# A change to a kernel

A Trainium2 kernel in Tile. Each change is traced through the code before it is run; then its result is given, and at the end why.

## The inputs

From the reference program:

~~~python
D_MODEL = 1024
BATCH = 1
SEQ = 1024
DEPTH = 2
N_A = DEPTH // 2
N_B = DEPTH - N_A
N_META = 16
A_EXPAND = 128
A_HEADS = D_MODEL // A_EXPAND
A_DV = D_MODEL // A_HEADS
A_CHUNK = 64
B_HEADS = 16
B_HDIM = D_MODEL // B_HEADS
Q_BLOCK = 128
FG_BIAS_INIT = 2.0
D_FF = ((8 * D_MODEL // 3 + 63) // 64) * 64
CONV_W = 3
EPS = 1e-6
kernel_name = "yoco_hgrn2_fox_hybrid"
_drawn_inputs = setup_inputs
def setup_inputs(seed: int = 0) -> dict:
    key = jax.random.key(seed)
    ks = jax.random.split(key, 16)
    D = D_MODEL
    def nrm(k, shape, scale):
        return jax.random.normal(k, shape, jnp.float32) * scale
    return {
        "x": nrm(ks[0], (BATCH, SEQ, D), 1.0),
        "meta_tokens": nrm(ks[1], (N_META, D), 1.0),
        "norm_gains": 1.0 + nrm(ks[2], (DEPTH, 4, D), 0.05),
        "a_w_in": nrm(ks[3], (N_A, D, 4 * D), D ** -0.5),
        "a_lb_logits": nrm(ks[4], (N_A + 1, D), 0.1),
        "a_head_norm": 1.0 + nrm(ks[5], (N_A, D), 0.05),
        "a_w_out": nrm(ks[6], (N_A, D, D), D ** -0.5),
        "kv_norm": 1.0 + nrm(ks[7], (D,), 0.05),
        "kv_w": nrm(ks[8], (D, 2 * D + B_HEADS), D ** -0.5),
        "fg_b": FG_BIAS_INIT + nrm(ks[9], (B_HEADS,), 0.1),
        "b_w_q": nrm(ks[10], (N_B, D, D), D ** -0.5),
        "b_w_out": nrm(ks[11], (N_B, D, D), D ** -0.5),
        "ffn_w_up": nrm(ks[12], (DEPTH, D, 2 * D_FF), D ** -0.5),
        "ffn_conv": nrm(ks[13], (DEPTH, CONV_W, 2 * D_FF), CONV_W ** -0.5),
        "ffn_w_down": nrm(ks[14], (DEPTH, D_FF, D), D_FF ** -0.5),
    }
def setup_inputs(seed=0):
    import zlib
    import numpy as np
    out = dict(_drawn_inputs(seed))
    spreads = {}
    factors = {}
    for name, (base, spread) in spreads.items():
        noise = np.random.default_rng([zlib.crc32(name.encode()), seed]).standard_normal(out[name].shape)
        drawn = base * np.exp(spread * noise) if base else spread * noise
        out[name] = __import__('jax').numpy.asarray(drawn.astype(out[name].dtype))
    for name, factor in factors.items():
        out[name] = (out[name] * factor).astype(out[name].dtype)
    return out
~~~

## The kernel

This version passes the check below. Lines that stand in the diff are not repeated here, as marked.

~~~python
from contextlib import ExitStack
import concourse.bass as bass
import concourse.tile as tile
from concourse import mybir
from concourse.masks import make_identity
from concourse._compat import with_exitstack
F32 = mybir.dt.float32
F32R = mybir.dt.float32r
BF16 = mybir.dt.bfloat16
I8 = mybir.dt.int8
U32 = mybir.dt.uint32
AF = mybir.ActivationFunctionType
ALU = mybir.AluOpType
AX = mybir.AxisListType
PSUM = bass.MemoryType.PSUM
P = 128
D = 1024
KT = D // P
NMETA = 16
SEQ = 1024
T = NMETA + SEQ
HEADS = 8
CH = 64
NPAIR = SEQ // (2 * CH)
DFF = 2752
FT = (DFF + P - 1) // P
EPS = 1e-6
BLK_A = [(0, 348), (348, 346), (694, 346)]
BLK_B = [(14, 342), (356, 342), (698, 342)]
# ... lines 30 to 36 stand in the diff
              kv_w, fg_b, w_q, w_ob, w_up, convw, w_dn, out, dbg=None, stage=99):
    nc = tc.nc
    A, V, G, PE = nc.scalar, nc.vector, nc.gpsimd, nc.tensor
    cst = ctx.enter_context(tc.tile_pool(name="cst", bufs=1))
    ar = ctx.enter_context(tc.tile_pool(name="ar", bufs=1))
    sm = ctx.enter_context(tc.tile_pool(name="sm", bufs=1))
    ps = ctx.enter_context(tc.tile_pool(name="ps", bufs=1, space=PSUM))
    cnt = [0]
    def nm(s):
        cnt[0] += 1
        return f"{s}_{cnt[0]}"
    def unit(i, name, dt=F32):
        return ar.tile([P, T], dt, tag=f"u{i}", name=nm(name))
# ... lines 50 to 56 stand in the diff
    make_identity(nc, ident)
    ones = cst.tile([P, P], F32, name="ones")
    V.memset(ones, 1.0 / D)
    eps = cst.tile([P, 1], F32, name="eps")
    V.memset(eps, EPS)
    gsb = cst.tile([P, 9, KT], F32, name="gsb")
    nc.sync.dma_start(gsb, gains)
    hg = cst.tile([P, KT], F32, name="hg")
    nc.sync.dma_start(hg, head_g)
    lb2 = cst.tile([P, 2, KT], F32, name="lb2")
    nc.sync.dma_start(lb2, lbl)
    cw = cst.tile([P, 2, 2 * FT - 1, 3], F32, name="cw")
    nc.sync.dma_start(cw, convw)
    lmx = cst.tile([P, KT], F32, name="lmx")
    V.tensor_max(lmx, lb2[:, 0], lb2[:, 1])
    for j in range(2):
        V.tensor_sub(lb2[:, j], lb2[:, j], lmx)
    A.activation(lb2, lb2, AF.Exp)
    V.tensor_add(lmx, lb2[:, 0], lb2[:, 1])
    V.reciprocal(lmx, lmx)
    V.tensor_mul(lmx, lb2[:, 0], lmx)
    fa = cst.tile([P, KT], F32, name="fa")
    V.tensor_scalar(fa, lmx, -0.5, 0.5, ALU.mult, ALU.add)
    nfa = cst.tile([P, KT], F32, name="nfa")
    V.tensor_scalar(nfa, fa, -1.0, None, ALU.mult)
    fb = cst.tile([P, KT], F32, name="fb")
    V.tensor_add(fb, fa, lmx)
    def split(hi, lo, src):
        A.copy(hi, src)
        V.tensor_sub(lo, src, f(hi))
    class Weights:
        def __init__(self, raws, slots):
            self.raws, self.slots, self.r, self.s = raws, slots, 0, 0
        def load(self, parts, name):
            raw = unit(self.raws[self.r % len(self.raws)], "raw")
            self.r += 1
            a, b = self.slots[self.s % len(self.slots)]
            self.s += 1
            wh = unit(a, name + "h", F32R)
            wl = unit(b, name + "l", F32R)
            for dst, src in parts(raw):
                nc.sync.dma_start(dst, src)
            return raw, wh, wl
        def cols(self, w, c0s, gain=None, name="w"):
            n = P // len(c0s)
            r3 = lambda raw: raw[:, :D].rearrange("p (k c) -> p k c", c=P)
            raw, wh, wl = self.load(
                lambda raw: [(r3(raw)[:, :, i * n:(i + 1) * n], w[:, c0:c0 + n].rearrange("(k p) c -> p k c", p=P))
# ... lines 105 to 115 stand in the diff
        for j, ((wh, wl), (xh, xl)) in enumerate(pairs):
            PE.matmul(pt, wh, xh[:, sl], start=(j == 0), stop=False)
            PE.matmul(pt, wh, xl[:, sl], start=False, stop=False)
            PE.matmul(pt, wl, xh[:, sl], start=False, stop=(j == n - 1))
    def proj(w, x, blocks, tag="pj"):
        for t0, n in blocks:
            pt = psum(tag)[:, :n]
# ... lines 123 to 133 stand in the diff
    def sumsq(acc, src):
        if acc is None:
            acc = tmp(src.shape[-1], "acc")
            A.activation(acc, src, AF.Square)
# ... lines 138 to 169 stand in the diff
            nc.sync.dma_start(dv[:, kt, sl], us[kt][:, sl])
# ... lines 171 to 191 stand in the diff
    V.memset(smask[:, 0:1], 0.0)
    V.memset(smask[:, NMETA:T].rearrange("p (c t) -> p c t", t=CH)[:, :, 0:1], 0.0)
    cmask = cst.tile([P, 4, P], I8, name="cmask")
# ... lines 195 to 203 stand in the diff
    t3 = lambda u: u[:, :D].rearrange("p (j v) -> p j v", v=P)
    pr = lambda j: slice(NMETA + j * P, NMETA + (j + 1) * P)
    def head(h):
        s_u = unit(33, "s")
        lf = unit(34, "lf")
        b_u = unit(35, "b")
        d_u = unit(36, "d")
# ... lines 211 to 224 stand in the diff
        V.tensor_sub(d_u[:, :NMETA], b_u[:, NMETA - 1:NMETA].to_broadcast([P, NMETA]), b_u[:, :NMETA])
        dv = d_u[:, NMETA:].rearrange("p (c t) -> p c t", t=CH)
        bv = b_u[:, NMETA:].rearrange("p (c t) -> p c t", t=CH)
        V.tensor_sub(dv, bv[:, :, CH - 1:CH].to_broadcast([P, 2 * NPAIR, CH]), bv)
        eb = lf
        A.activation(eb, b_u, AF.Exp)
# ... lines 231 to 242 stand in the diff
            pm = psum("g")
            PE.transpose(pm[:NMETA, :P], src[:, :NMETA], ident)
            A.copy(mt[:, j], pm[:NMETA, :P])
            for b4 in range(2):
                pt = psum("g")
                for j4 in range(4):
                    PE.transpose(pt[:, j4 * P:(j4 + 1) * P], src[:, pr(4 * b4 + j4)], ident)
                A.copy(dst[:, 4 * b4:4 * b4 + 4].rearrange("p j v -> p (j v)"), pt)
        decay = sm.tile([P, 2 * NPAIR + 1], F32, tag="decay", name=nm("decay"))
        V.tensor_copy(decay[:, 0:1], eb[:, NMETA - 1:NMETA])
        V.tensor_copy(decay[:, 1:], eb[:, NMETA:].rearrange("p (c t) -> p c t", t=CH)[:, :, CH - 1])
        pm = psum("g")
        PE.matmul(pm[:NMETA, :NMETA], ki[:, :NMETA], qi[:, :NMETA], start=True, stop=True)
        V.memset(am, 0.0)
        V.copy_predicated(am, cmask[:NMETA, 0, :NMETA], pm[:NMETA, :NMETA])
        for b4 in range(2):
            pt = psum("g")
            for j4 in range(4):
                s = pr(4 * b4 + j4)
                PE.matmul(pt[:, j4 * P:(j4 + 1) * P], ki[:, s], qi[:, s], start=True, stop=True)
            V.copy_predicated(at[:, 512 * b4:512 * b4 + 512], cmask.rearrange("p j c -> p (j c)"), pt)
        atv = t3(at)
        pm = psum("g")
        PE.matmul(pm[:, :P], mt[:, 1], mt[:, 0], start=True, stop=True)
        V.tensor_copy(S[:, 0], pm[:, :P])
        pm = psum("g")
        PE.matmul(pm[:NMETA, :P], am, mt[:, 0], start=True, stop=True)
        om = tmp(P, "om")[:NMETA]
        A.copy(om, pm[:NMETA, :P])
        for j in range(NPAIR):
            q4 = j % 4
            if q4 == 0:
                pd = [psum("pd") for _ in range(2)]
                po = psum("po")
            oc = slice(q4 * P, (q4 + 1) * P)
            for c in range(2):
                if 2 * j + c < 15:
                    cs = slice(c * CH, (c + 1) * CH)
                    PE.matmul(pd[c][:, oc], kt_[cs, j], vt[cs, j], start=True, stop=True)
            PE.matmul(po[:, oc], atv[:, j], vt[:, j], start=True, stop=False)
            for c in range(2):
                n = 2 * j + c
                tk = slice(NMETA + n * CH, NMETA + (n + 1) * CH)
                PE.matmul(po[c * CH:(c + 1) * CH, oc], qi[:, tk], S[:, n % 8], start=False, stop=True)
                if n < 15:
                    V.scalar_tensor_tensor(S[:, (n + 1) % 8], S[:, n % 8], decay[:, n + 1:n + 2], pd[c][:, oc],
                                           ALU.mult, ALU.add)
            if q4 == 3:
                A.copy(on[:, j - 3:j + 1].rearrange("p j v -> p (j v)"), po)
        ss = sm.tile([P, NPAIR + 1], F32, tag="ss", name=nm("ss"))
        sq = t3(unit(46, "sq"))
        A.activation(sq, on, AF.Square)
        V.memset(ss, 1.0)
        V.tensor_reduce(ss[:, :NPAIR], sq, AX.X, ALU.add)
        A.activation(sq[:NMETA, 0], om, AF.Square)
        V.tensor_reduce(ss[:NMETA, NPAIR:], sq[:NMETA, 0], AX.X, ALU.add)
        A.activation(ss, ss, AF.Sqrt, scale=1.0 / P, bias=eps)
        V.reciprocal(ss, ss)
        V.tensor_mul(on, on, ss[:, :NPAIR].unsqueeze(2).to_broadcast([P, NPAIR, P]))
        V.tensor_scalar(om, om, ss[:NMETA, NPAIR:], None, ALU.mult)
        o_u[h] = unit(16 + h, f"o{h}")
        def out(pt, sl):
            V.scalar_tensor_tensor(o_u[h][:, sl], pt, hg[:, hs], sg[:, sl], ALU.mult, ALU.mult)
        pm = psum("g")
        PE.transpose(pm[:, :NMETA], om, ident[:NMETA, :NMETA])
        out(pm[:, :NMETA], slice(0, NMETA))
        for b4 in range(2):
            pt = psum("g")
            for j4 in range(4):
                PE.transpose(pt[:, j4 * P:(j4 + 1) * P], on[:, 4 * b4 + j4], ident)
            out(pt, slice(NMETA + 512 * b4, NMETA + 512 * b4 + 512))
    V.tensor_scalar(hg, hg, 0.5, None, ALU.mult)
    for h in range(HEADS):
        head(h)
    if stage == 1:
        return dump(o_u)
    def mixer_out(o, w, blocks, WW, oh, ol, mix, done):
        ou = [None] * KT
        def part(kts):
            ws = {}
            for kt in kts:
                ou[kt] = (unit(oh[kt], f"oh{kt}", F32R), unit(ol[kt], f"ol{kt}", F32R))
                a, b = blocks[0][0], blocks[-1][0] + blocks[-1][1]
                split(ou[kt][0][:, a:b], ou[kt][1][:, a:b], o(kt)[:, a:b])
                ws[kt] = WW.rows(w, kt * P)
            return ws
        ws = part(range(4))
        mx = [None] * KT
        for ot in range(KT):
            mx[ot] = unit(mix[ot], f"mix{ot}")
            for t0, n in blocks:
                pt, sl = psum("pj")[:, :n], slice(t0, t0 + n)
                mm3(pt, [(ws[kt](ot), ou[kt]) for kt in range(4)], sl)
                A.copy(mx[ot][:, sl], pt)
        ws = part(range(4, 8))
        for t0, n in blocks:
            sl = slice(t0, t0 + n)
            acc = None
# ... lines 341 to 348 stand in the diff
    XS = [0, 1, 2, 3, 8, 9, 10, 11, 20, 21, 22, 23, 38, 40, 24, 25]
    XU = {}
    def xunits(kt):
        if kt not in XU:
# ... lines 353 to 415 stand in the diff
                acc = None
                for ot in range(KT):
                    if ci == 0:
                        acc_u[ot] = unit(accu[ot], f"acc{ot}")
                    for b0, bn in ([(t0, n)] if last else blocks):
# ... lines 421 to 441 stand in the diff
            nc.sync.dma_start(t, h_dram[1][kt])
            nc.sync.dma_start(dbg.rearrange("(k p) t -> k p t", p=P)[kt], t)
        return
    y = x2 = [xunits(kt) for kt in range(KT)]
    QT, NQ = 114, 9
    identb = cst.tile([P, QT], BF16, name="identb")
    V.tensor_copy(identb, ident[:, :QT])
    maskb = cst.tile([P, QT], BF16, name="maskb")
    G.memset(maskb, 0.0)
    G.affine_select(maskb, maskb, pattern=[[-1, QT]], compare_op=ALU.is_ge, fill=-1e30, base=0, channel_multiplier=1)
    fgb = cst.tile([BH, 1], F32, name="fgb")
    nc.sync.dma_start(fgb, fg_b)
    wf = unit(13, "wfg", F32R)[:, :KT * 64].rearrange("p (k c) -> p k c", c=64)
    V.memset(wf.bitcast(U32), 0)
    wr = tmp(KT * BH, "wr").rearrange("p (k c) -> p k c", c=BH)
    nc.sync.dma_start(wr, kv_w[:, 2 * D:].rearrange("(k p) c -> p k c", p=P))
    V.tensor_mul(wr, wr, gsb[:, 8].unsqueeze(2).to_broadcast([P, KT, BH]))
    A.copy(wf[:, :, :BH], wr)
    V.tensor_sub(wf[:, :, 32:32 + BH], wr, f(wf[:, :, :BH]))
    z, za, zc = unit(6, "z")[:BH], unit(7, "za")[:BH], unit(12, "zc")[:BH]
    for t0, n in BLK_A:
        pt, sl = psum("pj")[:, :n], slice(t0, t0 + n)
        for kt in range(KT):
            for j in range(2):
# ... lines 466 to 471 stand in the diff
    V.tensor_scalar(z, z, fgb, 0.0, ALU.add, ALU.min)
    V.tensor_sub(za, za, z)
    V.memset(z, 1.0)
# ... lines 475 to 482 stand in the diff
        return slots[(count[key] - 1) % len(slots)]
    def pieces(w):
        k = -(-w // 512)
        b = [2 * round(w * j / k / 2) for j in range(k)] + [w]
        return list(zip(b[:-1], b[1:]))
    def heads(hp):
# ... lines 489 to 502 stand in the diff
            if k4 < 2:
                for k in range(4):
                    PE.transpose(pt[:, k * P:(k + 1) * P], vT[:, (4 * k4 + k) * P:(4 * k4 + k + 1) * P], ident)
                p3 = pt.rearrange("p (k c) -> p k c", c=P)
                for j in range(2):
                    d = vs[j][:, 4 * k4:4 * k4 + 4]
                    A.copy(d[:, :, :HD], p3[:, :, j * HD:(j + 1) * HD])
                    V.tensor_sub(d[:, :, HD:], p3[:, :, j * HD:(j + 1) * HD], f(d[:, :, :HD]))
            else:
                PE.transpose(pt[:NMETA, :P], vT[:, SEQ:], ident)
                for j in range(2):
                    A.copy(tail[:, j, :HD], pt[:NMETA, j * HD:(j + 1) * HD])
# ... lines 515 to 532 stand in the diff
            for i in range(3):
                q0 = g0 + i * QT
                kn = q0 + QT
                L = unit(rot("p", PU), "L")
                c4 = sm.tile([P, 8], F32, tag="c4", name=nm("c4"), bufs=4)[:QT]
                pad = min(T, -(-kn // P) * P)
                if pad > kn:
                    G.memset(L[:QT, kn:pad], 0.0)
                pcs = pieces(kn)
                for x, (a, b) in enumerate(pcs):
                    pt = psum("pd")[:QT, :b - a]
                    lastp = x == len(pcs) - 1
                    PE.matmul(pt, q[0][:, q0:q0 + QT], k[:, a:b], start=True, stop=False)
                    PE.matmul(pt, q[1][:, q0:q0 + QT], k[:, a:b], start=False, stop=not lastp)
                    if lastp:
                        PE.matmul(pt[:, b - a - QT:], identb[:QT], maskb[:QT], start=False, stop=True)
                    V.tensor_tensor_reduce(L[:QT, a:b], pt, cn[:QT, a:b], 1.0, -3e38 if x == 0 else c4[:, x - 1:x],
                                           ALU.add, ALU.max, c4[:, x:x + 1])
                V.tensor_scalar(c4[:, 4:5], c4[:, len(pcs) - 1:len(pcs)], -1.0, None, ALU.mult)
                A.activation(L[:QT, :kn], L[:QT, :kn], AF.Exp, bias=c4[:, 4:5], accum_out=c4[:, 5:6])
                V.reciprocal(c4[:, 6:7], c4[:, 5:6])
                V.tensor_scalar(L[:QT, :kn], L[:QT, :kn], c4[:, 6:7], None, ALU.mult)
                pu.append((L, kn))
# ... lines 556 to 579 stand in the diff
    def dump_dram(src):
        for kt in range(KT):
            t = unit(26, "dbg")
            nc.sync.dma_start(t[:, B0:], src[kt][:, B0:])
            nc.sync.dma_start(dbg.rearrange("(k p) t -> k p t", p=P)[kt][:, B0:], t[:, B0:])
    if stage == 4:
        return dump_dram(o_dram)
    def oload(kt):
# ... lines 588 to 605 stand in the diff
    import numpy as np
    a = {k: np.asarray(v) for k, v in inputs.items()}
    feat = lambda x: np.ascontiguousarray(x.reshape(-1, KT, P).transpose(2, 0, 1))
    w = {}
    w["hT"] = np.ascontiguousarray(np.concatenate([a["meta_tokens"], a["x"][0]], 0).T)
    w["gains"] = feat(np.concatenate([a["norm_gains"].reshape(8, D), a["kv_norm"][None]], 0))
    w["lbl"] = feat(a["a_lb_logits"])
    w["w_in"] = a["a_w_in"][0]
    w["head_g"] = feat(a["a_head_norm"])[:, 0]
    w["w_oa"] = a["a_w_out"][0]
    w["kv_w"] = a["kv_w"]
    w["fg_b"] = a["fg_b"].reshape(BH, 1)
    w["w_q"] = a["b_w_q"][0]
    w["w_ob"] = a["b_w_out"][0]
    w["w_up"] = a["ffn_w_up"]
    cw, nf = a["ffn_conv"], (FT - 1) * P
    full = lambda c: c[..., :nf].reshape(2, 3, FT - 1, P)
    half = np.concatenate([cw[..., nf:DFF], cw[..., DFF + nf:]], -1)[:, :, None]
    cw = np.concatenate([full(cw[..., :DFF]), half, full(cw[..., DFF:])], 2)
    w["convw"] = np.ascontiguousarray(cw.transpose(3, 0, 2, 1))
    w["w_dn"] = a["ffn_w_down"]
    return {f"in_{k}_dram": np.ascontiguousarray(v) for k, v in w.items()}
def kernel(**inputs):
    import numpy as np
    import concourse.bacc as _bacc
    from concourse.bass_utils import run_bass_kernel_spmd as _run
    nc = _bacc.Bacc("TRN2", target_bir_lowering=False, num_devices=1)
    arrays = layout(inputs)
    args = [nc.dram_tensor(n, a.shape, mybir.dt.from_np(a.dtype), kind="ExternalInput").ap() for n, a in arrays.items()]
    args.append(nc.dram_tensor("out_0_dram", [D, SEQ], F32, kind="ExternalOutput").ap())
    with tile.TileContext(nc) as tc:
        tile_yoco(tc, *args)
    r = _run(nc, [arrays], core_ids=[0])
    return np.ascontiguousarray(r.results[0]["out_0_dram"].T)[None]
~~~

## The check

Each version is built for the chip and then run in the instruction-level simulator with its race detector on. The run must end, and the outputs must be finite and agree with the reference within bounds. A version can fail by a data race, a semaphore race, a deadlock, NaN or inf, wrong values, a read of memory that it has not written, or a refusal by the build. The simulator fills memory that was never written with NaN and refuses most reads of bytes that still belong to an earlier tile. Tile gives a tile its slot at its first write; tiles of one tag take their slots in the order in which the code first writes them, while other ready work may be reordered; a deadlock over slots is found when the kernel is built.

## Change 1, to the kernel above

~~~diff
--- before.py
+++ after.py
@@ -30,7 +30,8 @@
 BH = 16
 HD = 64
 HID = [(j * P, P) for j in range(DFF // P)] + [(DFF // P * P, DFF % P)]
-CHUNKS = [[FT - 1, 0, 1], *[[j, j + 1, j + 2] for j in range(2, 17, 3)], [17, 18, 19, 20]]
+CHUNKS = [[0, 1, 2], [3, 4, FT - 1], *[[j, j + 1, j + 2] for j in range(5, 17, 3)], [17, 18, 19, 20]]
+OFF = 1000
 PSB = {"pj": 3, "g": 2, "pd": 2, "po": 1}
 @with_exitstack
 def tile_yoco(ctx: ExitStack, tc: tile.TileContext, hT, gains, lbl, w_in, head_g, w_oa,
@@ -50,7 +51,7 @@
     def psum(tag):
         return ps.tile([P, 512], F32, tag=tag, name=nm(tag), bufs=PSB[tag])
     def tmp(n, name="t"):
-        return sm.tile([P, 348], F32, tag="t", name=nm(name), bufs=6)[:, :n]
+        return sm.tile([P, 350], F32, tag="t", name=nm(name), bufs=6)[:, :n]
     def f(ap):
         return ap.bitcast(F32)
     ident = cst.tile([P, P], F32, name="ident")
@@ -105,11 +106,13 @@
                              for i, c0 in enumerate(c0s)], name)
             if gain is not None:
                 G.tensor_mul(r3(raw), r3(raw), gain.unsqueeze(2).to_broadcast([P, KT, P]))
-            split(wh[:, :D], wl[:, :D], raw[:, :D])
+            with tc.high_priority(offset=OFF):
+                split(wh[:, :D], wl[:, :D], raw[:, :D])
             return lambda kt: (wh[:, kt * P:(kt + 1) * P], wl[:, kt * P:(kt + 1) * P])
         def rows(self, w, r0, n=P, name="w"):
             raw, wh, wl = self.load(lambda raw: [(raw[:n, :D], w[r0:r0 + n, :])], name)
-            split(wh[:n, :D], wl[:n, :D], raw[:n, :D])
+            with tc.high_priority(offset=OFF):
+                split(wh[:n, :D], wl[:n, :D], raw[:n, :D])
             return lambda ot: (wh[:n, ot * P:(ot + 1) * P], wl[:n, ot * P:(ot + 1) * P])
     def mm3(pt, pairs, sl):
         n = len(pairs)
@@ -123,11 +126,11 @@
             sl = slice(t0, t0 + n)
             mm3(pt, [(w(kt), x[kt]) for kt in range(KT)], sl)
             yield pt, sl
-    def rstd_of(acc):
+    def rstd_of(acc, r=None):
         n = acc.shape[-1]
         pt = psum("g")[:, :n]
         PE.matmul(pt, ones, acc, start=True, stop=True)
-        r = tmp(n, "rstd")
+        r = tmp(n, "rstd") if r is None else r
         A.activation(r, pt, AF.Sqrt, bias=eps)
         V.reciprocal(r, r)
         return r
@@ -138,32 +141,32 @@
         else:
             sq = tmp(src.shape[-1], "sq")
             A.activation(sq, src, AF.Square)
-            V.tensor_add(acc, acc, sq)
+            G.tensor_add(acc, acc, sq)
         return acc
     def post(acc, m, sl, gpost, res, keep, pre=None):
         n = sl.stop - sl.start
-        r = rstd_of(acc)
+        r1 = rstd_of(acc)
         acc = None
         for kt in range(KT):
             mk = m[kt][:, sl]
-            rs = tmp(n, "res")
+            rs = sm.tile([P, 348], F32, tag="res", name=nm("res"), bufs=3)[:, :n]
             nc.sync.dma_start(rs, res[kt][:, sl])
-            V.scalar_tensor_tensor(mk, mk, gsb[:, gpost, kt:kt + 1], r, ALU.mult, ALU.mult)
+            V.scalar_tensor_tensor(mk, mk, gsb[:, gpost, kt:kt + 1], r1, ALU.mult, ALU.mult)
             V.tensor_add(mk, mk, rs)
-            nc.sync.dma_start(keep(kt, sl), mk if keep(kt, sl).shape[-1] == n else mk[:, n - keep(kt, sl).shape[-1]:])
+            dst = keep(kt, sl)
+            nc.sync.dma_start(dst, mk[:, n - dst.shape[-1]:])
             if pre is not None:
+                split_gain(pre[1][kt], mk, pre[0], kt, sl)
                 acc = sumsq(acc, mk)
-        if pre is None:
-            return
-        r = rstd_of(acc)
-        g, xh, xl = pre
-        for kt in range(KT):
-            mk = m[kt][:, sl]
-            if g is None:
-                V.tensor_mul(mk, mk, r)
-            else:
-                V.scalar_tensor_tensor(mk, mk, gsb[:, g, kt:kt + 1], r, ALU.mult, ALU.mult)
-            split(xh[kt][:, sl], xl[kt][:, sl], mk)
+        if pre is not None:
+            rstd_of(acc, pre[2][:, sl])
+    def split_gain(x, src, g, kt, sl):
+        xh, xl = x[0][:, sl], x[1][:, sl]
+        if g is None:
+            return split(xh, xl, src)
+        g = gsb[:, g, kt:kt + 1]
+        A.mul(xh, src, g)
+        V.scalar_tensor_tensor(xl, src, g, f(xh), ALU.mult, ALU.subtract)
     def dump(us, sl=slice(0, T)):
         dv = dbg.rearrange("(k p) t -> p k t", p=P)
         for kt in range(KT):
@@ -171,21 +174,18 @@
     h_dram = [nc.dram_tensor(f"h{j}", [KT, P, T], F32, kind="Internal").ap() for j in range(3)]
     o_dram = nc.dram_tensor("ob", [KT, P, T], F32, kind="Internal").ap()
     c_dram = nc.dram_tensor("cneg", [BH, T], F32, kind="Internal").ap()
-    hnh = [unit(kt, f"hnh{kt}", F32R) for kt in range(KT)]
-    hnl = [unit(8 + kt, f"hnl{kt}", F32R) for kt in range(KT)]
-    hn = list(zip(hnh, hnl))
+    hn = [(unit(kt, f"hnh{kt}", F32R), unit(8 + kt, f"hnl{kt}", F32R)) for kt in range(KT)]
     x0 = [unit(16 + kt, f"x{kt}") for kt in range(KT)]
+    r0 = unit(47, "r0")
     hTv = hT.rearrange("(k p) t -> k p t", p=P)
     for t0, n in BLK_A:
         sl = slice(t0, t0 + n)
         acc = None
         for kt in range(KT):
             nc.sync.dma_start(x0[kt][:, sl], hTv[kt][:, sl])
+            split_gain(hn[kt], x0[kt][:, sl], 0, kt, sl)
             acc = sumsq(acc, x0[kt][:, sl])
-        r = rstd_of(acc)
-        for kt in range(KT):
-            V.scalar_tensor_tensor(x0[kt][:, sl], x0[kt][:, sl], gsb[:, 0, kt:kt + 1], r, ALU.mult, ALU.mult)
-            split(hnh[kt][:, sl], hnl[kt][:, sl], x0[kt][:, sl])
+        rstd_of(acc, r0[:, sl])
     W = Weights([30, 31], [(24, 25), (26, 27), (28, 29)])
     smask = unit(32, "smask", BF16)
     V.memset(smask, 1.0)
@@ -195,9 +195,8 @@
     G.memset(cmask, 1)
     G.affine_select(cmask, cmask, pattern=[[0, 4], [1, P]], compare_op=ALU.is_ge, fill=0, base=0, channel_multiplier=-1)
     V.memset(cmask[0:CH, :, CH:P], 0)
-    atb = [unit(44 + j, f"atb{j}") for j in range(2)]
-    for a in atb:
-        G.memset(a, 0.0)
+    at = unit(44, "at")
+    G.memset(at, 0.0)
     ssb = cst.tile([P, NPAIR + 1], F32, name="ssb")
     V.memset(ssb, 1.0)
     o_u = [None] * HEADS
@@ -211,14 +210,17 @@
         vT = unit(37, "vT")
         sg = unit(38 + h % 2, "sg")
         qi = unit(40 + h % 2, "qi")
-        vt, kt_, S, on = (t3(unit(i, n)) for i, n in ((42, "vt"), (43, "kt"), (46, "S"), (47, "on")))
-        at = atb[h % 2]
+        vt, kt_, S = (t3(unit(i, n)) for i, n in ((42, "vt"), (43, "kt"), (46, "S")))
+        on = kt_
         hs = slice(h, h + 1)
         for pt, sl in proj(W.cols(w_in, [D + h * P]), hn, BLK_A):
-            A.activation(s_u[:, sl], pt, AF.Tanh, scale=0.5)
+            V.tensor_mul(s_u[:, sl], pt, r0[:, sl])
+            A.activation(s_u[:, sl], s_u[:, sl], AF.Tanh, scale=0.5)
         for pt, sl in proj(W.cols(w_in, [3 * D + h * P]), hn, BLK_A):
-            A.activation(sg[:, sl], pt, AF.Tanh, scale=0.5)
-            V.scalar_tensor_tensor(sg[:, sl], sg[:, sl], 1.0, pt, ALU.add, ALU.mult)
+            V.tensor_mul(sg[:, sl], pt, r0[:, sl])
+            th = tmp(sl.stop - sl.start, "th")
+            A.activation(th, sg[:, sl], AF.Tanh, scale=0.5)
+            V.scalar_tensor_tensor(sg[:, sl], th, 1.0, sg[:, sl], ALU.add, ALU.mult)
         A.activation(lf, s_u, AF.Ln, scale=fa[:, hs], bias=fb[:, hs])
         V.tensor_scalar(s_u, s_u, nfa[:, hs], fa[:, hs], ALU.mult, ALU.add)
         V.tensor_tensor_scan(b_u, smask, lf, 0.0, ALU.mult, ALU.add)
@@ -231,12 +233,13 @@
         A.activation(b_u, b_u, AF.Exp, scale=-1.0)
         A.activation(d_u, d_u, AF.Exp)
         for pt, sl in proj(W.cols(w_in, [2 * D + h * P]), hn, BLK_A):
-            A.copy(vT[:, sl], pt)
+            V.tensor_mul(vT[:, sl], pt, r0[:, sl])
         V.tensor_mul(b_u, b_u, s_u)
         V.tensor_mul(d_u, d_u, s_u)
         ki, ko = b_u, d_u
         for pt, sl in proj(W.cols(w_in, [h * P]), hn, BLK_A):
             V.tensor_mul(qi[:, sl], pt, eb[:, sl])
+            G.tensor_mul(qi[:, sl], qi[:, sl], r0[:, sl])
         mt = tmp(2 * P, "mt")[:NMETA].rearrange("p (j v) -> p j v", v=P)
         am = sm.tile([NMETA, NMETA], F32, tag="am", name=nm("am"))
         for src, dst, j in ((vT, vt, 0), (ko, kt_, 1)):
@@ -341,8 +344,9 @@
             for ot in range(KT):
                 pt = psum("pj")[:, :n]
                 mm3(pt, [(ws[kt](ot), ou[kt]) for kt in range(4, 8)], sl)
-                V.tensor_add(mx[ot][:, sl], mx[ot][:, sl], pt)
-                acc = sumsq(acc, mx[ot][:, sl])
+                with tc.high_priority(offset=OFF):
+                    V.tensor_add(mx[ot][:, sl], mx[ot][:, sl], pt)
+                    acc = sumsq(acc, mx[ot][:, sl])
             done(acc, mx, sl)
         return mx
     W = Weights([30, 31], [(24, 25), (26, 27), (28, 29), (38, 40), (37, 44), (42, 43), (46, 47), (39, 41)])
@@ -353,63 +357,71 @@
             XU[kt] = (unit(XS[2 * kt], f"xh{kt}", F32R), unit(XS[2 * kt + 1], f"xl{kt}", F32R))
         return XU[kt]
     class Lazy:
-        def __init__(self, j):
-            self.j = j
         def __getitem__(self, kt):
-            return xunits(kt)[self.j]
+            return xunits(kt)
+    r1 = unit(32, "r1")
     keep = lambda j: lambda kt, sl: h_dram[j][kt][:, sl]
     mx = mixer_out(lambda kt: o_u[kt], w_oa, BLK_A, W, [0, 1, 2, 3, 16, 17, 18, 19], [8, 9, 10, 11, 33, 34, 35, 36],
                    [4, 5, 6, 7, 12, 13, 14, 15],
-                   lambda acc, m, sl: post(acc, m, sl, 1, hTv, keep(0), (2, Lazy(0), Lazy(1))))
+                   lambda acc, m, sl: post(acc, m, sl, 1, hTv, keep(0), (2, Lazy(), r1)))
     if stage == 2:
         for kt in range(KT):
             t = unit(26, "dbg")
             nc.sync.dma_start(t, h_dram[0][kt])
             nc.sync.dma_start(dbg.rearrange("(k p) t -> k p t", p=P)[kt], t)
         return
-    def ffn(l, blocks, x, WW, hid, accu, done):
+    def ffn(l, blocks, x, r, WW, hid, accu, done):
         acc_u = [None] * KT
-        hn_, cur = 0, []
-        def conv(pt, j, halo):
+        def conv(pt, j, last, sl):
             n = pt.shape[-1]
+            u = tmp(n + 2, "u")
             y = tmp(n, "y")
-            A.activation(y, pt, AF.Copy, scale=cw[:, l, j, 2:3])
-            V.scalar_tensor_tensor(y[:, 1:], pt[:, :n - 1], cw[:, l, j, 1:2], y[:, 1:], ALU.mult, ALU.add)
-            V.scalar_tensor_tensor(y[:, 2:], pt[:, :n - 2], cw[:, l, j, 0:1], y[:, 2:], ALU.mult, ALU.add)
-            if halo is not None:
-                V.scalar_tensor_tensor(y[:, :1], halo[:, 1:], cw[:, l, j, 1:2], y[:, :1], ALU.mult, ALU.add)
-                V.scalar_tensor_tensor(y[:, :2], halo, cw[:, l, j, 0:1], y[:, :2], ALU.mult, ALU.add)
-            nh = sm.tile([P, 2], F32, tag="halo", name=nm("halo"), bufs=4)
-            V.tensor_copy(nh, pt[:, n - 2:])
-            return y, nh
+            V.tensor_mul(u[:, 2:], pt, r[:, sl])
+            if last is None:
+                G.memset(u[:, :2], 0.0)
+            else:
+                G.tensor_copy(u[:, :2], last)
+            A.activation(y, u[:, 2:], AF.Copy, scale=cw[:, l, j, 2:3])
+            V.scalar_tensor_tensor(y, u[:, 1:n + 1], cw[:, l, j, 1:2], y, ALU.mult, ALU.add)
+            V.scalar_tensor_tensor(y, u[:, :n], cw[:, l, j, 0:1], y, ALU.mult, ALU.add)
+            return y, u[:, n:]
+        def tile_up(j):
+            c0, m = HID[j]
+            hh, hl = (unit(i, f"h{j}", F32R) for i in hid[count["hid"] % len(hid)])
+            count["hid"] += 1
+            ws = [WW.cols(w_up[l], [c0]), WW.cols(w_up[l], [DFF + c0])] if m == P else [WW.cols(w_up[l], [c0, DFF + c0])]
+            halo = [None, None]
+            def block(t0, n):
+                sl, y = slice(t0, t0 + n), []
+                for i, w in enumerate(ws):
+                    pt = psum("pj")[:, :n]
+                    mm3(pt, [(w(kt), x[kt]) for kt in range(KT)], sl)
+                    with tc.high_priority(offset=OFF):
+                        yi, halo[i] = conv(pt, j + i * FT, halo[i], sl)
+                    y.append(yi)
+                if m < P:
+                    y.append(tmp(n, "yv"))
+                    A.copy(y[1][:m], y[0][m:2 * m])
+                yg, yv = y[0][:m], y[1][:m]
+                A.activation(yg, yg, AF.Silu)
+                V.tensor_mul(yv, yv, yg)
+                split(hh[:m, sl], hl[:m, sl], yv)
+            return (hh[:m], hl[:m]), block
+        count = {"hid": 0}
         for ci, ch in enumerate(CHUNKS):
-            hs = []
-            for j in ch:
-                c0, m = HID[j]
-                hh = unit(hid[hn_ % len(hid)][0], f"hh{j}", F32R)
-                hl = unit(hid[hn_ % len(hid)][1], f"hl{j}", F32R)
-                hn_ += 1
-                hs.append((hh[:m], hl[:m]))
-                if m == P:
-                    wg, wv = WW.cols(w_up[l], [c0]), WW.cols(w_up[l], [DFF + c0])
-                else:
-                    wg, wv = WW.cols(w_up[l], [c0, DFF + c0]), None
-                hg_ = hv_ = None
+            if ci == 0:
+                ups = [tile_up(j) for j in ch]
                 for t0, n in blocks:
-                    sl = slice(t0, t0 + n)
-                    pt = psum("pj")[:, :n]
-                    mm3(pt, [(wg(kt), x[kt]) for kt in range(KT)], sl)
-                    yg, hg_ = conv(pt, j, hg_)
-                    if wv is not None:
-                        pt = psum("pj")[:, :n]
-                        mm3(pt, [(wv(kt), x[kt]) for kt in range(KT)], sl)
-                        yv, hv_ = conv(pt, FT + j, hv_)
-                    else:
-                        yv = tmp(n, "yv")
-                        A.copy(yv[:m], yg[m:2 * m])
-                    A.activation(yg[:m], yg[:m], AF.Silu)
-                    V.tensor_mul(yv[:m], yv[:m], yg[:m])
-                    split(hh[:m, sl], hl[:m, sl], yv[:m])
+                    for _, block in ups:
+                        block(t0, n)
+                hs = [h_ for h_, _ in ups]
+            else:
+                hs = []
+                for j in ch:
+                    h_, block = tile_up(j)
+                    for t0, n in blocks:
+                        block(t0, n)
+                    hs.append(h_)
             ws = [WW.rows(w_dn[l], *HID[j]) for j in ch]
             last = ci == len(CHUNKS) - 1
             for t0, n in blocks if last else [(None, None)]:
@@ -421,21 +433,23 @@
                         sl = slice(b0, b0 + bn)
                         pt = psum("g")[:, :bn]
                         mm3(pt, [(w(ot), h_) for w, h_ in zip(ws, hs)], sl)
-                        if ci == 0:
-                            A.copy(acc_u[ot][:, sl], pt)
-                        else:
-                            V.tensor_add(acc_u[ot][:, sl], acc_u[ot][:, sl], pt)
-                        if last:
-                            acc = sumsq(acc, acc_u[ot][:, sl])
+                        with tc.high_priority(offset=OFF):
+                            if ci == 0:
+                                A.copy(acc_u[ot][:, sl], pt)
+                            else:
+                                V.tensor_add(acc_u[ot][:, sl], acc_u[ot][:, sl], pt)
+                            if last:
+                                acc = sumsq(acc, acc_u[ot][:, sl])
                 if last:
                     done(acc, acc_u, slice(t0, t0 + n))
     HIDS = [(16, 33), (17, 34), (18, 35), (19, 36)]
     ACCS = [4, 5, 6, 7, 12, 13, 14, 15]
-    W = Weights([30, 31, 32, 45], [(26, 27), (28, 29), (37, 44), (42, 43), (46, 47), (39, 41)])
+    W = Weights([30, 31], [(26, 27), (28, 29), (37, 44), (42, 43), (46, 47), (39, 41)])
     x1 = [xunits(kt) for kt in range(KT)]
     XU = {}
-    ffn(0, BLK_A, x1, W, HIDS, ACCS,
-        lambda acc, m, sl: post(acc, m, sl, 3, h_dram[0], keep(1), (None, Lazy(0), Lazy(1))))
+    r2 = unit(32, "r2")
+    ffn(0, BLK_A, x1, r1, W, HIDS, ACCS,
+        lambda acc, m, sl: post(acc, m, sl, 3, h_dram[0], keep(1), (None, Lazy(), r2)))
     if stage == 3:
         for kt in range(KT):
             t = unit(26, "dbg")
@@ -466,6 +480,7 @@
                 PE.matmul(pt[:64], wf[:, kt], y[kt][j][:, sl], start=(kt + j == 0), stop=(kt + j == KT))
         A.copy(za[:, sl], pt[32:32 + BH])
         V.tensor_add(z[:, sl], za[:, sl], pt[:BH])
+        V.tensor_mul(z[:, sl], z[:, sl], r2[:BH, sl])
     A.activation(za, z, AF.Abs, bias=fgb)
     A.activation(za, za, AF.Exp, scale=-1.0)
     A.activation(za, za, AF.Ln, bias=1.0)
@@ -475,8 +490,8 @@
     V.tensor_tensor_scan(zc, z, za, 0.0, ALU.mult, ALU.add)
     nc.sync.dma_start(c_dram, zc)
     W = Weights([30, 31], [(26, 27), (28, 29), (37, 44)])
-    KS, QS, VS = [42, 43, 46], [(39, 41), (45, 16)], [19, 33, 34, 35]
-    PU, PTS = [6, 7, 12, 13, 14], [(15, 47), (17, 32)]
+    KS, QS, VS = [42, 43, 46], [(39, 41), (18, 16)], [19, 33, 34, 35]
+    PU, PTS = [6, 7, 12, 13, 14], [15, 47, 17]
     count = {"p": 0, "pt": 0}
     def rot(key, slots):
         count[key] += 1
@@ -489,14 +504,16 @@
         ks = [unit(KS[(2 * hp + j) % 3], f"ks{j}", F32R) for j in range(2)]
         lo, hi = slice(0, HD), slice(HD, P)
         for pt, sl in proj(W.cols(kv_w, [hp * P], gsb[:, 8]), y, BLK_A):
+            k32 = tmp(sl.stop - sl.start, "k32")
+            V.tensor_mul(k32, pt, r2[:, sl])
             for j, (a, b) in enumerate(((lo, hi), (hi, lo))):
-                A.copy(ks[j][a, sl], pt[a])
-                V.tensor_sub(ks[j][b, sl], pt[a], f(ks[j][a, sl]))
+                A.copy(ks[j][a, sl], k32[a])
+                V.tensor_sub(ks[j][b, sl], k32[a], f(ks[j][a, sl]))
         vT = unit(36, "vT")
         for pt, sl in proj(W.cols(kv_w, [D + hp * P], gsb[:, 8]), y, BLK_A):
-            A.copy(vT[:, sl], pt)
+            V.tensor_mul(vT[:, sl], pt, r2[:, sl])
         vs = [unit(VS[(2 * hp + j) % 4], f"vs{j}", F32R)[:, :D].rearrange("p (k c) -> p k c", c=P) for j in range(2)]
-        tail = sm.tile([P, 348], F32R, tag="t", name=nm("tail"), bufs=6)[:NMETA, :2 * P].rearrange(
+        tail = sm.tile([P, 350], F32R, tag="t", name=nm("tail"), bufs=6)[:NMETA, :2 * P].rearrange(
             "p (k c) -> p k c", c=P)
         for k4 in range(3):
             pt = psum("g")
@@ -515,18 +532,18 @@
                     V.tensor_sub(tail[:, j, HD:], pt[:NMETA, j * HD:(j + 1) * HD], f(tail[:, j, :HD]))
         qs = [[unit(QS[j][i], f"q{j}{i}", F32R) for i in range(2)] for j in range(2)]
         for pt, sl in proj(W.cols(w_q, [hp * P], gsb[:, 4]), y, BLK_B):
+            q32 = tmp(sl.stop - sl.start, "q32")
+            V.scalar_tensor_tensor(q32, pt, HD ** -0.5, r2[:, sl], ALU.mult, ALU.mult)
             for j, (a, b) in enumerate(((lo, hi), (hi, lo))):
                 q1, q2 = qs[j]
-                A.mul(q1[a, sl], pt[a], HD ** -0.5)
-                A.mul(q2[b, sl], pt[a], HD ** -0.5)
-                V.scalar_tensor_tensor(q2[a, sl], pt[a], HD ** -0.5, f(q1[a, sl]), ALU.mult, ALU.subtract)
-                V.scalar_tensor_tensor(q1[b, sl], pt[a], HD ** -0.5, f(q1[a, sl]), ALU.mult, ALU.subtract)
-        o = unit(18, "o")
+                A.copy(q1[a, sl], q32[a])
+                A.copy(q2[b, sl], q32[a])
+                V.tensor_sub(q2[a, sl], q32[a], f(q1[a, sl]))
+                V.tensor_sub(q1[b, sl], q32[a], f(q1[a, sl]))
         for j in range(2):
             cn = unit(4 + j, "cn")
             nc.sync.dma_start(cn, c_dram[2 * hp + j:2 * hp + j + 1, :].to_broadcast([P, T]))
-            attend(qs[j], ks[j], vs[j], tail[:, j], cn, o, j)
-        nc.sync.dma_start(o_dram[hp][:, BLK_B[0][0]:], o[:, BLK_B[0][0]:])
+            attend(qs[j], ks[j], vs[j], tail[:, j], cn, o_dram[hp], j)
     def attend(q, k, v, tail, cn, o, j):
         for g0, gn in BLK_B:
             pu = []
@@ -556,24 +573,24 @@
             nk = -(-pu[-1][1] // P)
             av = psum("po")
             for kt in range(nk):
-                if kt % 3 == 0:
-                    th, tl = (unit(u, "pT", F32R) for u in rot("pt", PTS))
+                pT = unit(rot("pt", PTS), "pT", F32R)
+                th, tl = pT[:, :gn], pT[:, gn:2 * gn]
                 kw = min(P, T - kt * P)
                 f0 = min(i for i in range(3) if kt * P < pu[i][1])
                 pt = psum("g")
                 for i in range(f0, 3):
                     PE.transpose(pt[:kw, i * QT:(i + 1) * QT], pu[i][0][:QT, kt * P:kt * P + kw], ident[:QT, :QT])
-                c0 = (kt % 3) * gn
-                ps_, ts = slice(f0 * QT, gn), slice(c0 + f0 * QT, c0 + gn)
+                ps_ = ts = slice(f0 * QT, gn)
                 A.copy(th[:kw, ts], pt[:kw, ps_])
                 V.tensor_sub(tl[:kw, ts], pt[:kw, ps_], f(th[:kw, ts]))
                 vk = v[:, kt] if kw == P else tail
                 PE.matmul(av[:, ps_], vk, th[:kw, ts], start=(kt == 0), stop=False)
                 PE.matmul(av[:, ps_], vk, tl[:kw, ts], start=False, stop=(kt == nk - 1))
             r, r2 = slice(j * HD, (j + 1) * HD), slice((1 - j) * HD, (2 - j) * HD)
-            sl = slice(g0, g0 + gn)
-            A.copy(o[r, sl], av[r, :gn])
-            V.tensor_add(o[r, sl], o[r, sl], av[r2, :gn])
+            ot = tmp(gn, "o")
+            A.copy(ot[r], av[r, :gn])
+            V.tensor_add(ot[r], ot[r], av[r2, :gn])
+            nc.sync.dma_start(o[r, g0:g0 + gn], ot[r])
     for hp in range(KT):
         heads(hp)
     B0 = BLK_B[0][0]
@@ -588,18 +605,19 @@
         t = unit([36, 43][kt % 2], "oin")
         nc.sync.dma_start(t[:, B0:], o_dram[kt][:, B0:])
         return t
-    W = Weights([30, 31], [(26, 27), (28, 29), (37, 44), (19, 33), (39, 41), (45, 16), (17, 18), (34, 35)])
+    W = Weights([30, 31], [(26, 27), (28, 29), (37, 44), (19, 33), (39, 41), (18, 16), (26, 27), (28, 29)])
     XS = [0, 1, 2, 3, 8, 9, 10, 11, 36, 43, 46, 47, 42, 32, 19, 33]
     XU = {}
+    r3 = unit(17, "r3")
     mixer_out(oload, w_ob, BLK_B, W, [0, 1, 2, 3, 4, 5, 6, 7], [8, 9, 10, 11, 12, 13, 14, 15],
               [20, 21, 22, 23, 38, 40, 24, 25],
-              lambda acc, m, sl: post(acc, m, sl, 5, h_dram[1], keep(2), (6, Lazy(0), Lazy(1))))
+              lambda acc, m, sl: post(acc, m, sl, 5, h_dram[1], keep(2), (6, Lazy(), r3)))
     if stage == 5:
         return dump_dram(h_dram[2])
-    W = Weights([30, 31, 34, 35], [(26, 27), (28, 29), (37, 44), (39, 41), (45, 16), (17, 18)])
+    W = Weights([30, 31], [(37, 44), (34, 35), (39, 41), (18, 16), (26, 27), (28, 29)])
     x3 = [xunits(kt) for kt in range(KT)]
     outv = out.rearrange("(k p) t -> k p t", p=P)
-    ffn(1, BLK_B, x3, W, [(4, 12), (5, 13), (6, 14), (7, 15)], [20, 21, 22, 23, 38, 40, 24, 25],
+    ffn(1, BLK_B, x3, r3, W, [(4, 12), (5, 13), (6, 14), (7, 15)], [20, 21, 22, 23, 38, 40, 24, 25],
         lambda acc, m, sl: post(acc, m, sl, 7, h_dram[2],
                                 lambda kt, sl: outv[kt][:, max(sl.start - NMETA, 0):sl.stop - NMETA]))
 def layout(inputs):
~~~

### Trace

1. The diff, hunk by hunk.
 - `CHUNKS` is reordered: chunk 0 becomes `[0, 1, 2]` and the half tile `FT - 1` = 21 moves to chunk 1. `OFF = 1000` is new.
 - `tmp`: width 348 becomes 350, still `tag="t"`, `bufs=6`.
 - `cols`/`rows`: `split` is put under high priority.
 - `rstd_of` takes an optional output. `sumsq` adds on `G`. `post` uses a new tag `res` (3 bufs), and `split_gain` writes x without the rstd factor.
 - `hn` is written gain-scaled only; `r0` sits in u47.
 - `atb` (u44, u45) becomes `at` (u44); `on = kt_` (u43). The projections multiply by `r0`.
 - `mixer_out`: accumulate under priority; `r1` in u32.
 - `ffn`: `conv` is rewritten with `u` and `y` from `tmp`, the halo is a view of `u`, and chunk 0 loops blocks outside tiles. Weights lose raws 32 and 45.
 - `r2` in u32; `z`, K, V and Q are scaled by `r2`. The `attend` output goes from `tmp` to `o_dram`; `pT` holds hi and lo in one unit; PTS and QS change.
 - `r3` in u17; new weight slot lists.

2. Space. u45 goes (1040 × 4 = 4160 bytes). `res` adds 3 × 348 × 4 = 4176, `tmp` adds 6 × 8 = 48, and the halo tag loses 4 × 8 = 32. That is +32 bytes before padding. Growth before padding is small.

3. `split_gain`: is `xl` right? `A.mul(xh, src, g)` rounds src·g into F32R, then `src*g - f(xh)` gives the remainder. `src` is `x0` or `mk`, written by a DMA or by `V` before it. The rstd is per token, so it commutes with the projection over features, and the readers apply `r0`, `r1`, `r2` or `r3`. Forget gate, output gate, vT and q each have their multiply by `r0`. The values hold.

4. `on = kt_`: does `A.copy(on[:, j - 3:j + 1]...)` overwrite kt_ still needed? At j=3 it writes entries 0..3, and `pd` matmuls for j=4..7 read entries 4..7. At j=7 it writes 4..7 after their reads in code order, and Tile tracks the write-after-read on the same tile. Closed.

5. `at` shared by all heads: head h+1's `copy_predicated` follows head h's `po` matmuls as a tracked dependence. The mask is constant, so the zeros outside it stay. u44 later serves weights, after the last `at` read. Closed.

6. `r1` and `r2` both live in u32, one slot. `r2` is first written in `post` of the last chunk's block 0; `r1`'s last reader is the `conv` of the last chunk, which precedes that chunk's down projections. The release of `r1` needs nothing from `r2`. smask's last reader, the scan of head 7, also precedes `r1`. No cycle there.

7. Weights of chunk 0. `ups = [tile_up(j) for j in ch]` loads 3 × 2 = 6 pairs, all live through the block loop. W of `ffn(0)` has six slots: (26,27), (28,29), (37,44), (42,43), (46,47), (39,41). Exactly six fit; the `rows` loads come after the loop. For `ffn(1)` the list also has six distinct pairs. Hid slots: three of four. This closes.

8. The `t` tag in chunk 0. The question: how many `tmp` tiles stay alive across blocks? `conv` does `u = tmp(n + 2, "u")`, `y = tmp(n, "y")`, and ends with `return y, u[:, n:]`; `block` stores that as `halo[i]`. The old code copied two columns to a separate `halo` tag; the new code keeps the whole `u` tile. Its last reader is `G.tensor_copy(u[:, :2], last)` in the same tile's next block.
 In chunk 0 the loop is `for t0, n in blocks: for _, block in ups: block(t0, n)`. So the u tiles of all three tiles and both halves must outlive block 0: six tiles, with six slots.

9. Running it by hand, slots of `t`, at block (0, 348) with all six free:
 - j=0: u1, y1, u2, y2 are first written. After `split`, y1 and y2 are released. Held: u1, u2.
 - j=1: u3, y3, u4, y4 make six live. y3 and y4 are released. Held: u1..u4.
 - j=2, i=0: u5 takes the fifth, y5 the sixth. y5 is `yg`, read by Silu and by `V.tensor_mul(yv, yv, yg)`.
 - j=2, i=1: `V.tensor_mul(u[:, 2:], pt, r[:, sl])` is the first write of u6 and needs a seventh slot.
 
10. Who can release one? u1..u5 are released by the `G.tensor_copy(u[:, :2], last)` lines of block (348, 346). Those write u7 and later tiles of the same tag, first written after u6 in code order. y5 is released only after `V.tensor_mul(yv, yv, yg)`, which needs y6, computed from u6. Every release waits on u6, and u6 waits on a release: a cycle.

11. Can priority or reordering break it? `tc.high_priority` moves ready work, but tiles of one tag are first written in code order, so u7 cannot precede u6. Even granted u6, block 1 would start with six u tiles held and no slot for u7. Could some held u die early? Blocks of `BLK_A` are three, so `halo` is read in the second and third. No.

12. Is the old order saved elsewhere? Chunks after the first run tile by tile: two held u plus u and y, at most four or five. Only chunk 0 overflows, in both `ffn` calls.

13. Remaining places, briefly. `pT[:, gn:2 * gn]` reaches 684 of 1040 columns. `k32` and `q32` slices share partition starts with the `ks`/`q` operands read beside them, as before. The `r2` slice inside `attend` is local to that function and does not hide the unit in `heads`. In the later mixer, the slot list repeats (26,27) and (28,29), but four loads are live at once: first the first four pairs, then (39,41), (18,16), (26,27), (28,29). `G` operands in `sumsq`, the halo copy and `qi` are all in SBUF, so no PSUM access by GpSimd, which the Trainium skill's PSUM page forbids. These close.

14. Weighing: the slot cycle in chunk 0 of `ffn(0)` holds on every schedule and is met while the kernel is built, before any value is computed. The forecast is a deadlock over the `t` slots.

Verdict before the run: it deadlocks (chance of passing: 3 in 100).

### Result

The version deadlocked.

~~~text
DeadlockException: Deadlock detected!
Tile wh_841_6199 (needed by I-6202, InstTensorCopy from kernel.py::86) is waiting for a slot of tag 'u26' of pool 'ar' (bufs=1); all of that tag's slots are held by wh_765_5547.
Tile wh_844_6205 (needed by I-6208, InstTensorCopy from kernel.py::86) is waiting for a slot of tag 'u28' of pool 'ar' (bufs=1); all of that tag's slots are held by wh_768_5553.
Tile raw_846_6210 (needed by I-6213, InstDMACopy from kernel.py::99) is waiting for a slot of tag 'u30' of pool 'ar' (bufs=1); all of that tag's slots are held by raw_840_6198.
Tile raw_883_6490 (needed by I-6493, InstDMACopy from kernel.py::99) is waiting for a slot of tag 'u31' of pool 'ar' (bufs=1); all of that tag's slots are held by raw_843_6204.
Tile res_1573_12144 (needed by I-12145, InstDMACopy from kernel.py::153) is waiting for a slot of tag 'res' of pool 'sm' (bufs=3); all of that tag's slots are held by res_1561_12109, res_1565_12120, res_1569_12132.
Tile u_802_5779 (needed by I-5782, InstMemset from kernel.py::381) is waiting for a slot of tag 't' of pool 'sm' (bufs=6); all of that tag's slots are held by u_787_5611, u_790_5643, u_793_5679, u_796_5711, u_799_5747, y_800_5748.
Tile pj_810_5858 (needed by I-5859, InstMatmult from kernel.py::120) is waiting for a slot of tag 'pj' of pool 'ps' (bufs=3); all of that tag's slots are held by pj_801_5754, pj_804_5790, pj_807_5822.
If the tiles on a line above must be live at the same time, raise bufs= for their tag or give some of them another tag.
  line 654, in kernel: with tile.TileContext(nc) as tc:
~~~

## Trying a fix

Steps 8 to 10 found this fault. The `t` line shows `u_802` at an `InstMemset`, facing all six slots: u_787, u_790, u_793, u_796 and u_799 as halo views, plus y_800 as the gate. Carrying two copied columns instead must free each `u`.

~~~diff
--- before.py
+++ after.py
@@ -385,5 +385,7 @@
             V.scalar_tensor_tensor(y, u[:, 1:n + 1], cw[:, l, j, 1:2], y, ALU.mult, ALU.add)
             V.scalar_tensor_tensor(y, u[:, :n], cw[:, l, j, 0:1], y, ALU.mult, ALU.add)
-            return y, u[:, n:]
+            nh = sm.tile([P, 2], F32, tag="halo", name=nm("halo"), bufs=6)
+            V.tensor_copy(nh, u[:, n:])
+            return y, nh
         def tile_up(j):
             c0, m = HID[j]
~~~

Each `u` now ends inside its `conv`, so a block needs about four `t` tiles. Six halo slots cover chunk 0: a seventh halo is first written after the first one has been read into `u[:, :2]`. With 32-byte padding the tag takes 192 bytes per partition, inside the room the printed tiles suggest. The other lines look like followers of this cycle; a value or race fault it hid remains possible. Chance of passing: 80 in 100.

The patched version passed the check.

The pass confirms that the cycle over the `t` slots is gone, that six halo slots suffice, that the tag fits and that no second fault which the check can find was hidden; the patched version was not run on a chip. The patch cures the fault. It gives up only the change's halo as a view of `u`, at the price of one more two-column `V.tensor_copy` per `conv`, and keeps the block order of chunk 0.

## Why change 1 failed

The rule that decides the case is that tiles of one tag take their slots in the order in which the code first writes them; it comes from the check's text. So a later `u` cannot go first to free an earlier one. Before the change a separate `halo` tile carried the two columns, and each tile ran all its blocks before the next, so only two halos were carried at a time.

On a chip. The build stops while the instructions are being ordered, so no program exists and nothing reaches a chip.

The trace in hindsight. Steps 8 to 10 decided it. Step 9 names `V.tensor_mul(u[:, 2:], pt, r[:, sl])`, the first write of u6 in code order. The message names an `InstMemset`, which is `G.memset(u[:, :2], 0.0)`, the next write of the same tile; the tile and the cycle are the same. Recounted and right: +32 bytes in step 2, six weight pairs in step 7, five `t` tiles at most in the up projections of later chunks in step 12, 684 columns in step 13. The patched version's pass settles the doubts of steps 3 to 7 and 13 as far as the simulator goes.

To carry over. When a loop is turned so that several producers run per block, count the tiles of each tag that a returned view keeps alive until the next block, plus the temporaries in use, against `bufs`.
